# A change to a kernel

A Trainium2 kernel in raw Bass. Each change is traced through the code before it is run; then its result is given, and at the end why.

## The inputs

From the reference program:

~~~python
D_MODEL = 1024
BATCH = 1
SEQ = 512
DEPTH = 2
HEAD_DIM = 64
A_GROUPS = ((128, 1), (512, 4), (2048, 16))
A_HEADS_PER_GROUP = 4
A_N_GROUPS = len(A_GROUPS)
A_WIDTH = A_N_GROUPS * A_HEADS_PER_GROUP * HEAD_DIM
A_OUT = A_HEADS_PER_GROUP * HEAD_DIM
BLK = 128
B_CHUNK = 128
B_GROUPS = 4
B_WIDTH = 512
B_GROUP_DIM = B_WIDTH // B_GROUPS
C_WINDOWS = (2, 4, 8, 16)
C_GROUPS = len(C_WINDOWS)
C_WIDTH = 512
C_GROUP_DIM = C_WIDTH // C_GROUPS
N_BRANCH = 3
D_FF = 2816
EPS = 1e-6
Q_OFF = 0
K_OFF = Q_OFF + A_WIDTH
V_OFF = K_OFF + A_WIDTH
UB_OFF = V_OFF + A_WIDTH
VB_OFF = UB_OFF + B_WIDTH
C_OFF = VB_OFF + B_WIDTH
G_OFF = C_OFF + C_WIDTH
IN_WIDTH = G_OFF + N_BRANCH * D_MODEL
kernel_name = "hybrid_dilated_gmlp_pool_macaron"
_drawn_inputs = setup_inputs
def setup_inputs(seed: int = 0) -> dict:
    key = jax.random.key(seed)
    ks = jax.random.split(key, 32)
    f32 = jnp.float32
    nrm = lambda k, shape, fan_in: jax.random.normal(k, shape, f32) * (fan_in ** -0.5)
    gain = lambda k, shape: 1.0 + 0.05 * jax.random.normal(k, shape, f32)
    small = lambda k, shape: 0.01 * jax.random.normal(k, shape, f32)
    L = DEPTH
    return {
        "x": jax.random.normal(ks[0], (BATCH, SEQ, D_MODEL), f32),
        "ffn1_norm": gain(ks[1], (L, D_MODEL)),
        "ffn1_w_gate": nrm(ks[2], (L, D_MODEL, D_FF), D_MODEL),
        "ffn1_w_up": nrm(ks[3], (L, D_MODEL, D_FF), D_MODEL),
        "ffn1_w_down": nrm(ks[4], (L, D_FF, D_MODEL), D_FF),
        "mix_norm": gain(ks[5], (L, D_MODEL)),
        "w_in": nrm(ks[6], (L, D_MODEL, IN_WIDTH), D_MODEL),
        "b_gate": small(ks[7], (L, N_BRANCH * D_MODEL)),
        "b_ln_g": gain(ks[8], (L, B_WIDTH)),
        "b_ln_b": small(ks[9], (L, B_WIDTH)),
        "b_w_s": nrm(ks[10], (L, B_GROUPS, B_CHUNK, B_CHUNK), B_CHUNK),
        "b_b_s": gain(ks[11], (L, B_GROUPS, B_CHUNK)),
        "c_w": nrm(ks[12], (L, C_GROUPS, C_GROUP_DIM, C_GROUP_DIM), C_GROUP_DIM),
        "c_scale": gain(ks[13], (L, C_GROUPS, C_GROUP_DIM)),
        "w_proj_a": nrm(ks[14], (L, A_OUT, D_MODEL), A_OUT),
        "w_proj_b": nrm(ks[15], (L, B_WIDTH, D_MODEL), B_WIDTH),
        "w_proj_c": nrm(ks[16], (L, C_WIDTH, D_MODEL), C_WIDTH),
        "w_out": nrm(ks[17], (L, D_MODEL, D_MODEL), D_MODEL),
        "ffn2_norm": gain(ks[18], (L, D_MODEL)),
        "ffn2_w_gate": nrm(ks[19], (L, D_MODEL, D_FF), D_MODEL),
        "ffn2_w_up": nrm(ks[20], (L, D_MODEL, D_FF), D_MODEL),
        "ffn2_w_down": nrm(ks[21], (L, D_FF, D_MODEL), D_FF),
        "final_norm": gain(ks[22], (D_MODEL,)),
    }
def setup_inputs(seed=0):
    import zlib
    import numpy as np
    out = dict(_drawn_inputs(seed))
    spreads = {}
    factors = {'b_gate': 8.0,
     'b_ln_g': 4.196,
     'b_ln_b': 31.628,
     'b_b_s': 2.793,
     'c_scale': 2.969,
     'ffn2_norm': 3.483}
    for name, (base, spread) in spreads.items():
        noise = np.random.default_rng([zlib.crc32(name.encode()), seed]).standard_normal(out[name].shape)
        drawn = base * np.exp(spread * noise) if base else spread * noise
        out[name] = __import__('jax').numpy.asarray(drawn.astype(out[name].dtype))
    for name, factor in factors.items():
        out[name] = (out[name] * factor).astype(out[name].dtype)
    return out
~~~

## The kernel

This version passes the check below. Parts that the changes do not touch are left out, as marked.

~~~python
from contextlib import ExitStack, contextmanager
import concourse.bass as bass
from concourse import mybir
F32 = mybir.dt.float32
F32R = mybir.dt.float32r
BF16 = mybir.dt.bfloat16
I32 = mybir.dt.int32
ALU = mybir.AluOpType
ACT = mybir.ActivationFunctionType
P = 128
EPS = 1e-6
HEAD_DIM = 64
HEADS = 4
GROUPS = 3
WINDOW0 = 128
RES = 4
# ... lines 17 to 22 left out
class Count:
    def __init__(self, start=0):
        self.base, self.local, self.outer = start, 0, []
    def next(self, n=1):
        self.local += n
        return self.base + self.local
    def now(self, more=0):
        return self.base + (self.local + more)
# ... lines 31 to 46 left out
def trunk(nc, x, ffn1_norm, ffn1_w_gate, ffn1_w_up, ffn1_w_down, mix_norm, w_in, b_gate, b_ln_g,
# ... lines 48 to 63 left out
    ATT = HEADS * RES
    PAIRS = ATT // 2
    NEAR = 3 * P
    HQ = P // 2
    KEYS = NEAR + 2 * P
# ... lines 69 to 72 left out
    HALF = x.shape[1] // 2
    KH = KD // 2
# ... lines 75 to 80 left out
    with ExitStack() as ctx:
# ... lines 82 to 95 left out
        masks = at("masks", 110 * KB_, RES * KEYS, BF16)
        ident = at("ident", 116 * KB_, P)
        ones = at("ones", 116 * KB_ + 512, P)
        ones_r = at("ones_r", 115 * KB_, P, F32R)
        acc_hi = at("acc_hi", 178 * KB_, S, F32R)
# ... lines 101 to 103 left out
        M = 118 * KB_
        act_hi = at("act_hi", M, UNIT_K * S, F32R)
        act_lo = at("act_lo", M + 16 * KB_, UNIT_K * S, F32R)
        s_hi = at("s_hi", M + 32 * KB_, 7 * KH * HALF, F32R)
# ... lines 108 to 148 left out
        p_tile = [at(f"p_tile{s}", M + 36 * KB_ + s * 3 * KB_, KEYS) for s in range(2)]
        pT = [at("pT0", M + 42 * KB_, KEYS), at("pT1", M + 85 * KB_, KEYS)]
# ... lines 151 to 179 left out
        psum = [ctx.enter_context(nc.psum_tensor(f"psum{s}", [P, 2 * S], F32)) for s in range(2)]
        side = [ctx.enter_context(nc.psum_tensor(f"side{s}", [P, 2 * S], F32)) for s in range(2)]
        def sem(name):
            return ctx.enter_context(nc.semaphore(name))
# ... lines 184 to 206 left out
        side_evacuated = [sem(f"side_evacuated{s}") for s in range(2)]
# ... lines 208 to 236 left out
        pT_written = sem("pT_written")
        pT_made = sem("pT_made")
        head_done = sem("head_done")
        ya_hi_made = sem("ya_hi_made")
        head_made = sem("head_made")
        y_ready = sem("y_ready")
        gate_made = sem("gate_made")
        merged_made = sem("merged_made")
        merged_hi_made = sem("merged_hi_made")
        merged_ready = sem("merged_ready")
        dve_step = sem("dve_step")
        turned = sem("turned")
        out_made = [sem(f"out_made_{e}") for e in ("dve", "act")]
        loaded7 = [sem(f"loaded7_{i}") for i in range(3)]
        t_made = sem("t_made")
        p1_copied = sem("p1_copied")
        part_made = sem("part_made")
        product_done = sem("product_done")
        s_made = sem("s_made")
        s_hi_made = sem("s_hi_made")
# ... lines 257 to 264 stand in the diff
        SUMS_AT = D - P
        OUT_BANKS = (0, 2, 0, 1)
        def index7(n):
            return n - PART_AT[1 if n < PART_AT[2] else 2]
        def buffers7(n, s0):
            i = index7(n)
            return ((raw7, raw[1 - s0], raw[s0])[i % 3], (raw7_lo, raw_lo[1 - s0], raw_lo[s0])[i % 3],
                    t7_sum[s0][i % 3], t7_lo[s0][i % 3], (hi7_0, hi7_1[s0])[i % 2])
        def home_d(d, w):
            return w, w_hi[w] if d else hi_d, w_lo[w]
        def blocks(t):
            return t[:, :].rearrange("p (h k c n) -> p h k c n", h=2, k=KH, c=2)
        def tile7(t, at_col):
            return t[:, at_col:at_col + Q].rearrange("p (k n) -> p k n", n=P)
# ... lines 279 to 281 left out
        def _(sp):
# ... lines 283 to 290 left out
            for vec in (ffn1_norm, final_norm, mix_norm, ffn2_norm, b_gate, c_scale):
                if len(vec.shape) == 1:
                    src = vec.rearrange("(k p) -> k p", p=P)
                elif len(vec.shape) == 2:
# ... lines 295 to 317 left out
            def load_ffn(layer, w_gate, w_up, w_down, opened):
                s0 = 1 - load.slot if opened else load.slot
                g0 = counts["split_made"].now() - opened
# ... lines 321 to 395 left out
        def _(pool):
            def fill(t, c):
                nc.gpsimd.memset(t, c).then_inc(consts_made, 1)
            fill(ident[:, :], 0.0)
            fill(ones[:, :], 1.0)
            pool.wait_ge(consts_made, 2)
            nc.gpsimd.affine_select(out=ident[:, :], in_=ident[:, :], compare_op=ALU.not_equal, fill=1.0,
# ... lines 403 to 405 left out
            nc.gpsimd.memset(masks[:, NEAR + P:KEYS], MASKED).then_inc(mask_step, 1)
            n = 1
            for d in range(0, P, RES):
                m2 = masks[:, NEAR + P:KEYS]
# ... lines 410 to 414 left out
            for r in range(1, RES):
                nc.gpsimd.tensor_copy(masks[:, r * KEYS + NEAR + P:(r + 1) * KEYS], masks[:, NEAR + P:KEYS]).then_inc(mask_step, 1)
                n += 1
            for r in range(RES):
                near = masks[:, r * KEYS + P:r * KEYS + NEAR]
# ... lines 420 to 424 left out
                ends = masks[:, r * KEYS:r * KEYS + P]
# ... lines 426 to 430 left out
                m1 = masks[:, r * KEYS + NEAR:r * KEYS + NEAR + P]
# ... lines 432 to 435 left out
            for layer in range(DEPTH):
                pool.wait_ge(side_evacuated[1], 5 + layer * 4 + (2 * layer + 1) * (PART_PAIRS[2][1] - PART_PAIRS[1][0]))
# ... lines 438 to 440 left out
        def _(pe):
            counts = {k: Count() for k in ("ev0", "ev1", "sv0", "sv1", "h", "acc", "act", "w_sT", "pool_split",
                                           "vb", "p", "pT", "head", "y", "merged", "unit7", "s", "acc_split")}
            counts["unit"] = Count(2)
            pe_slot = [0]
            def begin(s):
                pe.wait_ge(evacuated[s], counts[f"ev{s}"].next())
                return psum[s]
            def begin_side(s):
                pe.wait_ge(side_evacuated[s], counts[f"sv{s}"].next())
                return side[s]
# ... lines 452 to 485 left out
            def norm_sums(by_token):
                pe.wait_ge(acc_ready, counts["acc"].next(1 + KD))
                o = begin_side(0)
                pe.wait_ge(acc_split, counts["acc_split"].next())
                nc.tensor.matmul(o[:, 0:S], ones_r[:, :], acc_hi[:, :], start=True, stop=False)
# ... lines 491 to 502 left out
            def product(o, col, x, w_h, w_l):
                for k in range(KH):
                    b = slice((x * KH + k) * HALF, (x * KH + k + 1) * HALF)
                    for n, (l, r) in enumerate(((w_h, s_hi), (w_h, s_lo), (w_l, s_hi))):
# ... lines 507 to 509 left out
            def unit7(n, s0):
                s = n % 2
                o, o2 = begin(s), begin_side(s)
                _, w_lo_, _, t, hi = buffers7(n, s0)
                m = counts["unit7"].now()
# ... lines 515 to 532 left out
            def ffn(opening):
# ... lines 534 to 537 left out
                for n in range(2, 2 * PART_PAIRS[0][1]):
                    o = begin_side(1) if opening and n == 2 else begin(n % 2)
# ... lines 540 to 558 left out
            def turn_in(d, o):
                pe.wait_ge(x_loaded[d], 16)
                for c in range(2):
                    for t in range(TILES):
                        a = d * (2 * S) + t * UNIT_N + c * P
                        mm = nc.tensor.transpose(o[:, c * S + t * P:c * S + (t + 1) * P], x_in[:, a:a + P], ident[:, :])
                mm.then_inc(turned, 1)
            def keep_running(n):
                for _ in range(n):
                    nc.tensor.transpose(psum[0][:, S:S + P], ident[:, :], ident[:, :])
            keep_running(14)
            turn_in(0, begin_side(0))
            pe.wait_ge(gains_loaded, 16)
            nc.tensor.transpose(psum[0][:, 0:GAINS], vectors[0:GAINS, :], ident[0:GAINS, 0:GAINS]).then_inc(vectors_turned, 1)
            keep_running(10)
            turn_in(1, begin_side(1))
# ... lines 575 to 577 left out
            for q in range(D_PAIRS):
                if q == 1:
                    turn_in(2, begin(1))
                elif q == 2:
                    turn_in(3, begin_side(0))
# ... lines 583 to 596 left out
            nc.tensor.transpose(begin_side(1)[:, 0:N_VEC], vectors[0:N_VEC, :], ident[0:N_VEC, 0:N_VEC]).then_inc(vectors_turned, 1)
            for layer in range(DEPTH):
# ... lines 599 to 602 left out
                pe.wait_ge(head_made, counts["head"].now(1))
                pe.wait_ge(params_loaded, 16 * 5 + layer * (16 * 5))
                o = begin_side(1)
                for g in range(KB):
                    mm = nc.tensor.transpose(o[:, g * P:(g + 1) * P], w_s[:, g * P:(g + 1) * P], ident[:, :])
# ... lines 608 to 610 left out
                def pool_out(s):
                    pe.wait_ge(pool_split, counts["pool_split"].next())
                    o = begin_side(s)
# ... lines 614 to 639 left out
                def mix_chunks(s):
                    o = begin_side(s)
# ... lines 642 to 648 left out
                def turn_values(u):
                    pe.wait_ge(evacuated[u % 2], counts[f"ev{u % 2}"].now(1))
                    o = begin_side(V_SIDES[u])
                    for r in range(RES):
                        for c in range(2):
                            mm = nc.tensor.transpose(o[:, r * UNIT_N + c * P:r * UNIT_N + (c + 1) * P],
                                                     vT[u][:, c * S + r * P:c * S + (r + 1) * P], ident[:, :])
# ... lines 656 to 675 left out
                counts["ev0"].next(PHASE // (3 * KD) - 1)
                stream = dict(at=0, w=None)
                def project_to(end):
                    for q in range(stream["at"], end):
                        h, k, n = q // (3 * KD), q // 3 % KD, q % 3
                        c = h % 2
                        if q % (3 * KD) == 0:
                            pe.wait_ge(evacuated[0], free + max(h - 1, 0))
                            if c == 0:
                                stream["w"] = unit()
                        whi, wlo = stream["w"]
                        l, r = ((whi, h_hi), (whi, h_lo), (wlo, h_hi))[n]
                        mm = nc.tensor.matmul(psum[0][:, c * S:(c + 1) * S], l[:, k * UNIT_N + c * P:k * UNIT_N + (c + 1) * P],
                                              r[:, k * S:(k + 1) * S], start=(k == 0 and n == 0), stop=(k == KD - 1 and n == 2))
                        if k == KD - 1 and n == 2:
                            mm.then_inc(half_done if c == 0 else unit_done, 1)
                    stream["at"] = end
                def score_pair(n):
                    jp, r = divmod(n, RES)
                    t = qk[jp]
                    outs = (begin_side(0), begin(1))
                    if n == RES:
                        pe.wait_ge(evacuated[0], free + 6)
                    q, k = r * P, GROUPS * S
                    for h, k0, k1, col in ((0, 0, NEAR, 0), (1, P, NEAR, P), (1, NEAR, S, 0)):
                        for b in range(2):
                            nc.tensor.matmul(outs[b][h * HQ:(h + 1) * HQ, col:col + k1 - k0],
                                             t[rows_of(b), q + h * HQ:q + (h + 1) * HQ], t[rows_of(b), k + k0:k + k1],
                                             start=True, stop=True)
                    for g in range(1, GROUPS):
                        q, k = g * S + r * P, (GROUPS + g) * S + r * P
                        col = NEAR + (g - 1) * P
                        for h in range(2):
                            for b in range(2):
                                mm = nc.tensor.matmul(outs[b][h * HQ:(h + 1) * HQ, col:col + P],
                                                      t[rows_of(b), q + h * HQ:q + (h + 1) * HQ], t[rows_of(b), k:k + P],
                                                      start=True, stop=True)
                                if g == GROUPS - 1 and h == 1:
                                    mm.then_inc((side_done[0], scored_b)[b], 1)
                def turn_pair(n):
                    pe.wait_ge(p_made, counts["p"].next())
                    if n == 0:
                        pe.wait_ge(side_evacuated[1], counts["sv1"].now(1))
                    for c in range(KEYS // P):
# ... lines 720 to 733 stand in the diff
                    for m, (g, t, c0, q0, q1) in enumerate(parts):
                        for b in range(2):
                            col = t * A_WIDTH + g * A_OUT + (2 * jp + b) * HEAD_DIM
                            mm = nc.tensor.matmul(side[1][rows_of(b), KEYS + q0:KEYS + q1], v[:, col:col + HEAD_DIM],
# ... lines 738 to 752 stand in the diff
                        pe.wait_ge(head_made, counts["head"].now(1))
                    columns(begin(0), unit(), ya_hi, ya_lo, range(KA), True, True).then_inc(unit_done, 1)
                    columns(begin(1), unit(), yc_hi, yc_lo, range(KB), True, True).then_inc(unit_done, 1)
                pe.wait_ge(y_ready, counts["y"].next(2))
                project(True)
                with rounds(pe, D_PAIRS - 1, counts, unit=6, ev0=3, ev1=3):
                    for s in (0, 1, 0):
                        columns(begin(s), unit(), h_hi, h_lo, range(KD), True, True).then_inc(unit_done, 1)
                    project()
                counts["merged"].next(D_PAIRS)
                def need_merged(k):
                    if k % 2 == 0:
                        pe.wait_ge(merged_ready, counts["merged"].now(k // 2 + 1 - D_PAIRS))
                for s in OUT_BANKS:
                    o = begin(s) if s < 2 else begin_side(0)
# ... lines 768 to 772 left out
            def turn(t, k0, k1):
                o = (side + psum)[t]
                for k in range(k0, k1):
                    mm = nc.tensor.transpose(o[:, k * P:(k + 1) * P], xT[:, k * S + t * P:k * S + (t + 1) * P], ident[:, :])
                return mm
            pe.wait_ge(h_ready, counts["h"].next(D_PAIRS - 1))
            for t in range(TILES):
                begin_side(t) if t < 2 else begin(t - 2)
                turn(t, 0, KD - 2)
            pe.wait_ge(acc_ready, counts["acc"].next(1 + KD))
            token_sums(psum[1], SUMS_AT).then_inc(sums_made, 1)
# ... lines 784 to 789 left out
        def _(act):
            counts = {k: Count(1) for k in ("ev0", "ev1", "se0", "se1")}
            counts |= {k: Count() for k in ("unit", "raw0", "raw1", "act", "sd0", "sd1", "ln", "yb", "neg",
                                            "pT_written", "head", "merged", "unit7", "l0", "l1", "l2", "t", "s")}
            slot = [0]
            def split(k=UNIT_K, n=UNIT_N, parts=1, home=None, before=0):
# ... lines 796 to 798 left out
                act.wait_ge(unit_done, counts["unit"].now(2 - before))
                nc.scalar.activation((home[0] if home else w_hi[s])[:, 0:k * n], raw[s][:, 0:k * n], ACT.Copy).then_inc(hi_made, 1)
            def taken(s):
                if s < 2:
                    act.wait_ge(evacuated[s], counts[f"ev{s}"].next())
                else:
                    act.wait_ge(side_evacuated[s - 2], counts[f"se{s - 2}"].next())
            norms = [0]
            def sum_hi():
                norms[0] += 1
                act.wait_ge(acc_ready, norms[0] * (1 + KD))
                nc.scalar.activation(acc_hi[:, :], acc[:, :], ACT.Copy).then_inc(acc_hi_made, 1)
            def input_hi(gain, d):
                for c in range(2):
                    a = bass.ds(d * (2 * S) + c * S, S)
                    mm = nc.scalar.activation(h_hi[:, a], xT[:, a], ACT.Copy,
# ... lines 815 to 833 left out
            def root(cols=None):
                counts["sd0"].next()
                act.wait_ge(side_evacuated[0], counts["se0"].next())
# ... lines 837 to 843 left out
            def ffn(layer, gain, last):
                g0 = counts["unit"].now()
                opening = layer == 0 and not last
                s0 = 1 - slot[0] if last else slot[0]
                def sums_hi(made, which):
                    act.wait_ge(s_made, counts["s"].now(made))
                    for q in which:
                        a = slice(q * KH * HALF, (q + 1) * KH * HALF)
                        nc.scalar.activation(s_hi[:, a], s_sum[:, a], ACT.Copy).then_inc(s_hi_made, 1)
                def silu():
                    nc.scalar.activation(gs[:, :], gs[:, :], ACT.Silu).then_inc(silu_made, 1)
                def inner(i):
# ... lines 856 to 865 left out
                    if opening and i == 1:
                        act.wait_ge(side_evacuated[1], counts["se1"].next())
# ... lines 868 to 875 left out
                def inner_hi(i):
                    act.wait_ge(act_made, counts["act"].next())
                    nc.scalar.activation(pair(act_hi, i), us[:, :], ACT.Copy).then_inc(act_hi_made, 1)
                def done(n):
                    act.wait_ge(unit_done, g0 + n + 3)
                def hi(dst, src):
                    nc.scalar.activation(dst, src, ACT.Copy).then_inc(hi_made, 1)
# ... lines 883 to 896 left out
                def up_hi(i):
# ... lines 898 to 900 left out
                    nc.scalar.activation(pair(act_hi, i), us[:, :], ACT.Copy).then_inc(act_hi_made, 1)
                def split_d(k, d):
                    r, w, _ = home_d(d, slot[0])
                    slot[0] = 1 - slot[0]
                    if d == 1:
                        act.wait_ge(loaded7[0], counts["l0"].next(16))
                    else:
                        act.wait_ge(raw_loaded[r], counts[f"raw{r}"].next(16))
                    act.wait_ge(unit_done, counts["unit"].now(2))
# ... lines 910 to 914 left out
                for b, (p0, p1) in enumerate(PART_PAIRS):
                    n0, k = PART_AT[b], 2 * (p1 - p0)
                    if b > 0:
                        for n in range(n0, n0 + k):
                            m = counts["unit7"].now()
# ... lines 920 to 924 left out
                            elif n % 2:
                                counts["ev0"].next()
                                act.wait_ge(side_evacuated[0], counts["se0"].next())
# ... lines 928 to 931 left out
                            nc.scalar.activation(p1_copy, side[n % 2][:, S:S + HALF], ACT.Copy).then_inc(p1_copied, 1)
# ... lines 933 to 946 left out
                    for d in range(D_PAIRS):
# ... lines 948 to 952 left out
                        elif not final:
# ... lines 954 to 956 left out
                        elif not last or layer < DEPTH - 1:
# ... lines 958 to 961 left out
                        elif last and layer == DEPTH - 1:
# ... lines 963 to 973 left out
            nc.scalar.activation(ones_r[:, :], ones[:, :], ACT.Copy)
            def first_weights(q):
                a = slice(q * 2 * UNIT_N, (q + 1) * 2 * UNIT_N)
                act.wait_ge(first_loaded[q], 16)
                nc.scalar.activation(w_hi[0][:, a], raw[0][:, a], ACT.Copy).then_inc(first_hi, 1)
            first_weights(0)
            act.wait_ge(vectors_turned, 1)
            nc.scalar.activation(table[:, 0:GAINS], psum[0][:, 0:GAINS], ACT.Copy).then_inc(table_made, 1)
            act.wait_ge(table_made, 1)
            X_IN = (side[0], side[1], psum[1], side[0])
            def first_input(d, c):
                if c == 0:
                    act.wait_ge(turned, d + 1)
                nc.scalar.activation(h_hi[:, (2 * d + c) * S:(2 * d + c + 1) * S], X_IN[d][:, c * S:(c + 1) * S], ACT.Copy,
                                     scale=table[:, T_FFN1 + 2 * d + c:T_FFN1 + 2 * d + c + 1]).then_inc(first_h_hi, 1)
            def keep(d, taken_):
                act.wait_ge(first_h, 2 * d + 2)
                nc.scalar.activation(pair(xT, d), X_IN[d][:, :], ACT.Copy).then_inc(taken_, 1)
# ... lines 992 to 1005 left out
            keep(1, side_evacuated[1])
            keep(3, side_evacuated[0])
# ... lines 1008 to 1011 left out
            nc.scalar.activation(table[:, GAINS:N_VEC], side[1][:, GAINS:N_VEC], ACT.Copy).then_inc(side_evacuated[1], 1)
            act.wait_ge(side_evacuated[1], counts["se1"].next())
            for layer in range(DEPTH):
# ... lines 1015 to 1024 left out
                nc.scalar.activation(cw_hi[:, :], cw[:, :], ACT.Copy).then_inc(cw_hi_made, 1)
# ... lines 1026 to 1028 left out
                nc.scalar.activation(w_sT[:, :], side[1][:, 0:KB * P], ACT.Copy).then_inc(side_evacuated[1], 1)
                step()
                counts["ev1"].next()
                def pool_sums_hi(s):
                    act.wait_ge(pooled, layer * 4 + 2 * s + 2)
                    nc.scalar.activation(c_hi[:, 2 * s * S:2 * (s + 1) * S].rearrange("p (c s) -> p c s", s=S),
                                         c_pad[:, 2 * s * CP:2 * (s + 1) * CP].rearrange("p (c s) -> p c s", s=CP)[:, :, PAD:CP],
                                         ACT.Copy).then_inc(pool_hi_made, 1)
                def pool_hi(s):
                    act.wait_ge(side_done[s], counts[f"sd{s}"].next())
                    if s == 0:
                        counts["se0"].next()
                    for c in range(2):
                        g = 2 * s + c
                        mm = nc.scalar.activation(yc_hi[:, g * S:(g + 1) * S], side[s][:, c * S:(c + 1) * S], ACT.Copy,
# ... lines 1044 to 1049 left out
                for u in range(2):
                    act.wait_ge(evacuated[u], counts[f"ev{u}"].next())
                    nc.scalar.activation(pair(ub, u), pair(ub, u), ACT.Gelu).then_inc(gelu_made, 1)
                    pool_hi(u)
# ... lines 1054 to 1056 left out
                for u in range(2):
                    if u == 0:
                        step(home=third_home, before=1)
                    act.wait_ge(unit_done, counts["unit"].now(1 + u))
                    for t in range(2 * u, 2 * u + 2):
                        mm = nc.scalar.activation(vb[:, t * BW:(t + 1) * BW], psum[u][:, (t % 2) * BW:(t % 2 + 1) * BW], ACT.Gelu,
# ... lines 1063 to 1065 left out
                def gating_hi(s):
                    act.wait_ge(yb_made, counts["yb"].next())
                    nc.scalar.activation(pair(yb_hi, s), gs[:, :], ACT.Copy).then_inc(yb_hi_made, 1)
                act.wait_ge(ln_var_made, counts["ln"].next())
                nc.scalar.activation(ln_rs, ln_rs, ACT.Sqrt).then_inc(ln_std_made, 1)
                def take_values(u):
                    s = V_SIDES[u]
                    act.wait_ge(side_done[s], counts[f"sd{s}"].next())
                    nc.scalar.activation(
                        v[:, :].rearrange("p (r n) -> p r n", r=RES)[:, :, u * UNIT_N:(u + 1) * UNIT_N],
                        side[s][:, :].rearrange("p (r n) -> p r n", r=RES), ACT.Copy).then_inc(side_evacuated[s], 1)
                    if s == 0:
                        counts["se0"].next()
                for u in range(GROUPS):
                    step(parts=1 if u < GROUPS - 1 else 2)
                    counts[f"ev{u % 2}"].next()
                take_values(0)
                counts["sd0"].next()
                counts["se0"].next()
                gating_hi(0)
                step(parts=2)
                counts["ev1"].next()
                take_values(1)
                gating_hi(1)
                step(n=P)
                counts["ev0"].next()
                take_values(2)
                step(n=P)
# ... lines 1094 to 1100 stand in the diff
                    act.wait_ge(head_done, counts["head"].next(2))
                    dst = ya_hi[:, jp * S:(jp + 1) * S].rearrange("p (i r) -> p r i", r=RES)[:, r, :]
                    nc.scalar.activation(dst, side[1][:, KEYS:KEYS + P], ACT.Copy).then_inc(ya_hi_made, 1)
                def sigmoids(g, s, col):
                    act.wait_ge(evacuated[s], counts[f"ev{s}"].next())
                    for c in range(2):
                        mm = nc.scalar.activation(gate[g][:, c * S:(c + 1) * S], gate[g][:, c * S:(c + 1) * S], ACT.Sigmoid,
                                                  bias=table[:, bass.ds(col + (g * KD + c), 1)])
                    mm.then_inc(gate_made, 1)
                def exponential(b):
                    act.wait_ge(neg_max_made, counts["neg"].next())
# ... lines 1112 to 1129 stand in the diff
                        step()
                    for b in range(2):
                        exponential(b)
                    if n in (2, 3):
# ... lines 1134 to 1143 stand in the diff
                    step(KA)
                    sigmoids(2, 0, col)
                    step(KB)
                    step()
                    counts["ev1"].next(2)
                    counts["ev0"].next()
                    act.wait_ge(merged_made, counts["merged"].next())
                    nc.scalar.activation(pair(m_hi, d), gate[0][:, :], ACT.Copy).then_inc(merged_hi_made, 1)
                project(0, bias_col)
                with rounds(act, D_PAIRS - 1, counts, unit=6, raw0=48, raw1=48, ev0=3, ev1=3, merged=1) as i:
                    col = bias_col + i * 2 + 2
                    for g in range(3):
                        step(KB if g == 2 else UNIT_K)
                        if g < 2:
# ... lines 1158 to 1161 left out
                    residual(layer * KD + T_FFN2, d, s)
                ffn(layer, layer * KD + (T_FFN1 + KD), True)
            act.wait_ge(evacuated[1], counts["ev1"].next())
            nc.scalar.activation(norm_cols, norm_cols, ACT.Sqrt).then_inc(std_made, 1)
            act.wait_ge(rstd_made, 1 + 3 * DEPTH)
            for n, (t, c0, c1) in enumerate(OUT_ACT):
                act.wait_ge(turned, D_PAIRS + t + 1)
                nc.scalar.activation(x_out[:, t * D + c0:t * D + c1], (side + psum)[t][:, c0:c1], ACT.Copy,
                                     scale=norm_cols[:, t:t + 1]).then_inc(out_made[1], 1)
                act.wait_ge(out_made[1], n + 1)
                act.dma_start(out[0, t * P:(t + 1) * P, c0:c1], x_out[:, t * D + c0:t * D + c1]).then_inc(stored, 16)
        @block.vector
        def _(dve):
# ... lines 1175 to 1181 stand in the diff
                ins.then_inc(side_evacuated[s], 1)
                return counts[f"se{s}"].next()
            def chain(ins):
                ins.then_inc(dve_step, 1)
                dve.wait_ge(dve_step, counts["step"].next())
            def split(k=UNIT_K, n=UNIT_N, home=None):
                s = slot[0]
                slot[0] = 1 - s
                dve.wait_ge(hi_made, counts["hi"].next())
                a = slice(0, k * n)
                hi, lo = home or (w_hi[s], w_lo[s])
                nc.vector.tensor_tensor(lo[:, a], raw[s][:, a], hi[:, a].bitcast(F32), ALU.subtract).then_inc(split_made, 1)
            def step(k=UNIT_K, n=UNIT_N):
# ... lines 1195 to 1204 left out
            def scaled(dst, s):
                return nc.vector.tensor_tensor(dst, two(psum[s][:, :]), rstd2, ALU.mult)
# ... lines 1207 to 1212 left out
            def sum_lo():
                dve.wait_ge(acc_hi_made, counts["acc_hi"].next())
                nc.vector.tensor_tensor(acc_lo[:, :], acc[:, :], acc_hi[:, :].bitcast(F32), ALU.subtract).then_inc(acc_split, 1)
            def last_residual(scale, d, s):
                if d == D_PAIRS - 1:
                    for c in range(2):
# ... lines 1219 to 1222 left out
                        x_, src = xT[:, (2 * d + c) * S:(2 * d + c + 1) * S], psum[s][:, c * S:(c + 1) * S]
# ... lines 1224 to 1227 left out
                    for c in range(2):
                        dve.wait_ge(sq_made, counts["sq"].next())
                        dve.wait_ge(acc_ready, counts["acc"].now())
# ... lines 1231 to 1239 left out
            def take(scale, d, s):
                x_, src = pair(xT, d), (psum + side)[s][:, :]
# ... lines 1242 to 1248 left out
                else:
                    v_ = side_out(s - 2, i_)
                    dve.wait_ge(side_evacuated[s - 2], v_)
# ... lines 1252 to 1258 left out
            def add_squares(sq):
                dve.wait_ge(sq_made, counts["sq"].next())
                for c in range(2):
                    dve.wait_ge(acc_ready, counts["acc"].now())
# ... lines 1263 to 1267 left out
            def inverse_root(by_token):
                dve.wait_ge(side_done[0], counts["side0"].next())
                if by_token:
                    nc.vector.tensor_scalar(norm_cols, side[0][:, S:S + TILES], 1.0 / D, EPS, ALU.mult, ALU.add)
                side_out(0, nc.vector.tensor_scalar(rstd[:, :], side[0][:, 0:S], 1.0 / D, EPS, ALU.mult, ALU.add))
# ... lines 1273 to 1277 left out
            def ffn(layer, own, gain, last):
                g0 = counts["unit"].now()
# ... lines 1280 to 1297 left out
                def sums_lo(which):
                    for q in which:
                        dve.wait_ge(s_hi_made, counts["s_hi"].next())
                        a = slice(q * KH * HALF, (q + 1) * KH * HALF)
                        i_ = nc.vector.tensor_tensor(s_lo[:, a], s_sum[:, a], s_hi[:, a].bitcast(F32), ALU.subtract)
                    return i_
                def while_up(i):
                    if i == 1:
                        normalise_input(range(KH))
                    elif i == 2:
# ... lines 1308 to 1317 left out
                def inner(i):
# ... lines 1319 to 1327 left out
                    if opening and i == 1:
                        side_out(1, nc.vector.tensor_tensor(two(gs[:, :]), two(side[1][:, :]), rstd2, ALU.mult))
# ... lines 1330 to 1372 left out
                def split_d(k, d):
# ... lines 1374 to 1379 left out
                    if d == 1:
                        counts["l0"].next(16)
# ... lines 1382 to 1385 left out
                def unit7(b, n, n0, k, pending):
                    s = n % 2
                    m = counts["unit7"].now()
# ... lines 1389 to 1396 left out
                    chain(nc.vector.tensor_tensor(wide[:, :].rearrange("p (q t) -> p q t", t=HALF)[:, 0:3 + 4 * s:2 + 4 * s, :],
                                                  two_halves(psum[s][:, 0:S]), twice(p1_copy), ALU.add))
# ... lines 1399 to 1401 left out
                    chain(nc.vector.tensor_tensor(two_halves(u34[:, :]), two_halves(psum[s][:, S:2 * S]), twice(u2), ALU.add))
                    evac(s, nc.vector.tensor_tensor(dst[:, 3 * HALF:], psum[s][:, 3 * HALF:], u34[:, 0:HALF], ALU.add))
# ... lines 1404 to 1408 left out
                    v_ = side_out(s, nc.vector.tensor_tensor(dst[:, HALF:3 * HALF], side[s][:, 0:S], u34[:, :], ALU.add))
                    if s == 1:
                        dve.wait_ge(side_evacuated[1], v_)
# ... lines 1412 to 1415 left out
                for b, (p0, p1) in enumerate(PART_PAIRS):
# ... lines 1417 to 1426 left out
                    for d in range(D_PAIRS):
# ... lines 1428 to 1430 left out
                        elif not final:
                            lo_first(n0 + k + D_PAIRS)
                            lo_rest(n0 + k + D_PAIRS)
                        elif not last or layer < DEPTH - 1:
# ... lines 1435 to 1439 left out
                        elif b == 0 and d == 1:
                            sums_lo(HI_ORDER[2:5])
                        elif b == 0 and d == 2:
# ... lines 1443 to 1449 left out
                        elif last and layer == DEPTH - 1:
# ... lines 1451 to 1457 left out
            for s_, n in ((evacuated[0], 1), (evacuated[1], 1), (side_evacuated[0], 1), (side_evacuated[1], 1),
                          (split_made, 2), (unit_done, 2), (head_made, 1)):
# ... lines 1460 to 1464 left out
            X_IN = (side[0], side[1], psum[1], side[0])
# ... lines 1466 to 1479 left out
            side_out(0, nc.vector.tensor_copy(pair(xT, 0), side[0][:, :]))
# ... lines 1481 to 1491 left out
            counts["se0"].next()
# ... lines 1493 to 1503 left out
            for layer in range(DEPTH):
# ... lines 1505 to 1519 left out
                def pool_sums_lo(s):
                    dve.wait_ge(pool_hi_made, counts["pool_hi"].next())
# ... lines 1522 to 1526 left out
                def yc_lo_part(s):
                    dve.wait_ge(yc_hi_made, counts["yc_hi"].next())
                    for c in range(2):
                        g = 2 * s + c
                        i_ = nc.vector.scalar_tensor_tensor(yc_lo[:, g * S:(g + 1) * S], side[s][:, c * S:(c + 1) * S],
# ... lines 1532 to 1553 left out
                for u in range(2):
# ... lines 1555 to 1565 left out
                    counts[f"side{u}"].next()
# ... lines 1567 to 1570 left out
                for u in range(2):
                    dve.wait_ge(evacuated[u], counts[f"ev{u}"].now())
# ... lines 1573 to 1593 left out
                def gating(s):
                    dve.wait_ge(side_done[s], counts[f"side{s}"].next())
# ... lines 1596 to 1598 left out
                    v_ = side_out(s, nc.vector.tensor_tensor(
                        g4, side[s][:, :].rearrange("p (g b t) -> p g b t", g=2, t=CHUNK),
                        bias_s[:, 2 * s * CHUNK:2 * (s + 1) * CHUNK].rearrange("p (g t) -> p g t", t=CHUNK)
                        .unsqueeze(2).broadcast_to([P, 2, TILES, CHUNK]), ALU.add))
                    dve.wait_ge(side_evacuated[s], v_)
# ... lines 1604 to 1609 left out
                def take_values(u):
# ... lines 1611 to 1613 left out
                    for c in range(2):
                        i_ = nc.vector.tensor_tensor(
                            vT[u][:, c * S:(c + 1) * S].rearrange("p (r i) -> p i r", r=RES),
                            psum[u % 2][:, c * S:(c + 1) * S].rearrange("p (i r) -> p i r", r=RES), rstd_i, ALU.mult)
                    evac(u % 2, i_)
                for u in range(GROUPS):
                    if u > 0:
                        split()
                    if u == 2:
                        gating(0)
                        counts["side0"].next(2)
                        counts["se0"].next(2)
# ... lines 1626 to 1629 left out
                def take_qk(jp, chunk, s, c):
                    if chunk == GROUPS:
                        return nc.vector.tensor_tensor(qk[jp][:, chunk * S:(chunk + 1) * S], psum[s][:, c * S:(c + 1) * S],
                                                       rstd[:, :], ALU.mult)
                    d_ = qk[jp][:, chunk * S:(chunk + 1) * S].rearrange("p (r i) -> p i r", r=RES)
                    s_ = psum[s][:, c * S:(c + 1) * S].rearrange("p (i r) -> p i r", r=RES)
# ... lines 1636 to 1648 left out
                def head_lo(n):
                    jp, r = divmod(n, RES)
                    dve.wait_ge(ya_hi_made, counts["head"].next())
                    a = slice(jp * S, (jp + 1) * S)
                    nc.vector.tensor_tensor(ya_lo[:, a].rearrange("p (i r) -> p r i", r=RES)[:, r, :],
                                            side[1][:, KEYS:KEYS + P],
                                            ya_hi[:, a].rearrange("p (i r) -> p r i", r=RES)[:, r, :].bitcast(F32),
                                            ALU.subtract).then_inc(head_made, 1)
                def masked_max(n, b, scored):
                    r = n % RES
                    return nc.vector.tensor_tensor_reduce(
                        p_tile[b][:, :], scored[:, 0:KEYS], masks[:, r * KEYS:(r + 1) * KEYS],
                        1.0, 3 * MASKED, ALU.add, ALU.max, row_max[:, b:b + 1])
                def negate(b):
                    nc.vector.tensor_scalar(neg_max[:, b:b + 1], row_max[:, b:b + 1], -1.0, None,
# ... lines 1664 to 1674 stand in the diff
                    dve.wait_ge(evacuated[1], v_)
                    negate(1)
                def normalise(b):
                    dve.wait_ge(exp_made, counts["exp"].next())
                    chain(nc.vector.reciprocal(row_inv[:, b:b + 1], row_sum[:, b:b + 1]))
                    nc.vector.tensor_scalar(p_tile[b][:, :], p_tile[b][:, :], row_inv[:, b:b + 1], None,
                                            ALU.mult).then_inc(p_made, 1)
                def take_gate(g, s):
                    evac(s, scaled(two(gate[g][:, :]), s))
                dve.wait_ge(mask_step, MASK_STEPS)
                def take_half(h):
                    m, c = divmod(h, 2)
                    if c == 0:
                        dve.wait_ge(half_done, counts["half"].next())
                    else:
                        done()
                    if m < 3:
                        evac(0, take_qk(1, QK_UNITS[m][c], 0, c))
                    else:
# ... lines 1694 to 1702 stand in the diff
                        take_half((0, 2, 3, 5)[n])
# ... lines 1704 to 1718 stand in the diff
                    dve.wait_ge(gate_made, counts["gate"].next(2))
                    evac(1, nc.vector.tensor_tensor(gate[1][:, :], gate[1][:, :], psum[1][:, :], ALU.mult))
                    step(KB)
                    v_ = evac(0, nc.vector.tensor_tensor(gate[0][:, :], gate[0][:, :], psum[0][:, :], ALU.mult))
                    split()
                    dve.wait_ge(evacuated[0], v_)
                    chain(nc.vector.tensor_tensor(gate[0][:, :], gate[0][:, :], gate[1][:, :], ALU.add))
                    done()
                    dve.wait_ge(gate_made, counts["gate"].next())
                    v_ = evac(1, nc.vector.tensor_tensor(gate[2][:, :], gate[2][:, :], psum[1][:, :], ALU.mult))
                    dve.wait_ge(evacuated[1], v_)
                    nc.vector.tensor_tensor(gate[0][:, :], gate[0][:, :], gate[2][:, :], ALU.add).then_inc(merged_made, 1)
                    dve.wait_ge(merged_hi_made, counts["merged"].next())
# ... lines 1732 to 1734 left out
                with rounds(dve, D_PAIRS - 1, counts, unit=6, hi=6, ev0=3, ev1=3, step=1, gate=3, merged=1) as i:
                    for g in range(3):
                        step(KB if g == 2 else UNIT_K)
                        if g == 0:
                            dve.wait_ge(merged_ready, counts["merged"].now())
# ... lines 1740 to 1747 left out
            evac(1, nc.vector.tensor_scalar(norm_cols[:, 0:TILES], psum[1][:, SUMS_AT:SUMS_AT + TILES], 1.0 / D, EPS, ALU.mult, ALU.add))
# ... lines 1749 to 1751 left out
            for t, c0, c1 in OUT_DVE:
                dve.wait_ge(turned, D_PAIRS + t + 1)
                nc.vector.tensor_scalar(x_out[:, t * D + c0:t * D + c1], (side + psum)[t][:, c0:c1], norm_cols[:, t:t + 1],
# ... lines 1755 to 1769 left out
    shape = inputs["x"].shape
# ... lines 1771 to 1774 left out
~~~

## The check

Each version is built for the chip and then run in the instruction-level simulator with its race detector on. The run must end, and the outputs must be finite and agree with the reference within bounds. A version can fail by a data race, a semaphore race, a deadlock, NaN or inf, wrong values, a read of memory that it has not written, or a refusal by the build. The simulator fills memory that was never written with NaN and refuses most reads of bytes that still belong to an earlier tile.

## Change 1, to the kernel above

~~~diff
--- before.py
+++ after.py
@@ -257,8 +257,8 @@
         s_ready = sem("s_ready")
         block = ctx.enter_context(nc.Block())
         PHASE = 6 * 2 * 3 * KD
-        SCORES_AT = (10, 48, 86, 124, 162, 194, 226, 258)
-        TURNS_AT = (38, 76, 114, 152, 185, 217, 249, 281)
+        GROUPS_AT = (10, 48, 82, 122, 162, 194, 220, 245, 270, PHASE)
+        TURNED_B = KEYS
         MASK_STEPS = 1 + P // RES + (RES - 1) + 6 * RES
         OUT_DVE = ((0, 0, D // 2), (0, D // 2, D), (2, 0, D), (3, 0, D // 2))
         OUT_ACT = ((1, 0, D // 2), (1, D // 2, D), (3, D // 2, D))
@@ -720,14 +720,13 @@
                         mm = nc.tensor.transpose(side[1][:, c * P:(c + 1) * P], p_tile[0][:, c * P:(c + 1) * P], ident[:, :])
                     mm.then_inc(pT_written, 1)
                     pe.wait_ge(p_made, counts["p"].next())
-                    o = begin_side(0)
                     for c in range(KEYS // P):
-                        mm = nc.tensor.transpose(o[:, c * P:(c + 1) * P], p_tile[1][:, c * P:(c + 1) * P], ident[:, :])
+                        o, at_ = (side[0], TURNED_B + c * P) if c < 3 else (psum[1], TURNED_B + (c - 3) * P)
+                        mm = nc.tensor.transpose(o[:, at_:at_ + P], p_tile[1][:, c * P:(c + 1) * P], ident[:, :])
                     mm.then_inc(pT_written, 1)
                 def value_pair(n):
                     jp, r = divmod(n, RES)
-                    pe.wait_ge(pT_made, counts["pT"].next())
-                    pe.wait_ge(side_evacuated[0], counts["sv0"].now(1 if n == PAIRS - 1 else 0))
+                    pe.wait_ge(pT_made, counts["pT"].next(2))
                     pe.wait_ge(head_made, counts["head"].next())
                     parts = ((0, 1, P, 0, P), (0, 2, 2 * P, 0, P), (0, 0, 0, 0, HQ), (0, 3, HQ, HQ, P),
                              (1, r, NEAR, 0, P), (2, r, NEAR + P, 0, P))
@@ -738,15 +737,16 @@
                                                   pT[b][:, c0:c0 + q1 - q0], start=(m == 0), stop=(m == len(parts) - 1))
                             if m == len(parts) - 1:
                                 mm.then_inc(head_done, 1)
-                for n in range(PAIRS):
-                    project_to(SCORES_AT[n])
-                    score_pair(n)
-                    if n > 0:
-                        value_pair(n - 1)
-                    project_to(TURNS_AT[n])
-                    turn_pair(n)
-                project_to(PHASE)
-                value_pair(PAIRS - 1)
+                for n in range(PAIRS + 2):
+                    project_to(GROUPS_AT[n])
+                    if n > 1:
+                        value_pair(n - 2)
+                    if n < PAIRS:
+                        score_pair(n)
+                    if 0 < n <= PAIRS:
+                        if n > 1:
+                            pe.wait_ge(head_made, counts["head"].now(1))
+                        turn_pair(n - 1)
                 def project(last_head=False):
                     columns(begin(1), unit(), yb_hi, yb_lo, range(KB), True, True).then_inc(unit_done, 1)
                     if last_head:
@@ -1094,7 +1094,7 @@
                 step(parts=2)
                 counts["ev1"].next()
                 counts["sd0"].next(PAIRS)
-                counts["se0"].next(ATT)
+                counts["se0"].next(PAIRS)
                 counts["sd1"].next()
                 def head_hi(n):
                     jp, r = divmod(n, RES)
@@ -1112,18 +1112,20 @@
                     nc.scalar.activation(p_tile[b][:, :], p_tile[b][:, :], ACT.Exp, bias=neg_max[:, b:b + 1],
                                          accum_out=row_sum[:, b:b + 1]).then_inc(exp_made, 1)
                 def take_turned():
-                    act.wait_ge(pT_written, counts["pT_written"].next())
+                    act.wait_ge(pT_written, counts["pT_written"].next(2))
+                    nc.scalar.activation(pT[1][:, 0:3 * P], side[0][:, TURNED_B:TURNED_B + 3 * P], ACT.Copy)
+                    nc.scalar.activation(pT[1][:, 3 * P:KEYS], psum[1][:, TURNED_B:TURNED_B + 2 * P], ACT.Copy).then_inc(pT_made, 1)
                     nc.scalar.activation(pT[0][:, :], side[1][:, 0:KEYS], ACT.Copy).then_inc(pT_made, 1)
-                    act.wait_ge(pT_written, counts["pT_written"].next())
-                    nc.scalar.activation(pT[1][:, :], side[0][:, 0:KEYS], ACT.Copy).then_inc(side_evacuated[0], 1)
                 bias_col = T_BGATE + layer * (3 * KD)
                 counts["ev0"].next(6)
                 counts["ev1"].next(PAIRS)
                 for n in range(PAIRS):
                     if n == 0:
                         step(parts=2)
+                    if n > 1:
+                        head_hi(n - 2)
                     if n > 0:
-                        head_hi(n - 1)
+                        take_turned()
                     if n == 1:
                         step(parts=2)
                     if n == 5:
@@ -1134,10 +1136,11 @@
                         step()
                     if n == 6:
                         step(KB)
-                    take_turned()
                     if n in (5, 6):
                         counts["ev0"].next()
                         sigmoids(n - 5, 0, bias_col)
+                head_hi(PAIRS - 2)
+                take_turned()
                 head_hi(PAIRS - 1)
                 counts["ev0"].next()
                 def project(d, col):
@@ -1175,7 +1178,7 @@
             counts = {k: Count() for k in ("unit", "hi", "step", "h_hi", "sq", "acc", "side0", "side1", "std", "rstd",
                                            "silu", "act_hi", "gelu", "ln_std", "yc_hi", "yb_hi", "exp",
                                            "head", "gate", "merged", "pooled", "y", "half", "scored_b", "unit7",
-                                           "l0", "l1", "l2", "s_hi", "t", "acc_hi", "pool_hi")}
+                                           "l0", "l1", "l2", "s_hi", "t", "acc_hi", "pool_hi", "pT")}
             counts |= {k: Count(1) for k in ("ev0", "ev1", "se0", "se1")}
             slot = [0]
             def side_out(s, ins):
@@ -1664,11 +1667,12 @@
                                             ALU.mult).then_inc(neg_max_made, 1)
                 def score_max(n):
                     dve.wait_ge(side_done[0], counts["side0"].next())
+                    if n > 0:
+                        dve.wait_ge(pT_made, counts["pT"].next(2) - 1)
                     nc.vector.memset(small[:, 126:127], 0.0)
                     v_ = side_out(0, masked_max(n, 0, side[0]))
                     dve.wait_ge(side_evacuated[0], v_)
                     negate(0)
-                    counts["se0"].next()
                     dve.wait_ge(scored_b, counts["scored_b"].next())
                     nc.vector.memset(small[:, 126:127], 0.0)
                     v_ = evac(1, masked_max(n, 1, psum[1]))
@@ -1694,9 +1698,9 @@
                         evac(0, nc.vector.tensor_tensor(gate[m - 3][:, c * S:(c + 1) * S], psum[0][:, c * S:(c + 1) * S],
                                                         rstd[:, :], ALU.mult))
                 for n in range(PAIRS):
+                    if n > 1:
+                        head_lo(n - 2)
                     score_max(n)
-                    if n > 0:
-                        head_lo(n - 1)
                     normalise(0)
                     normalise(1)
                     if n < 4:
@@ -1704,15 +1708,20 @@
                         split()
                         if n in (0, 2):
                             take_half((1, None, 4)[n])
-                    elif n in (4, 7):
-                        take_half(6 if n == 4 else 10)
-                        take_half(7 if n == 4 else 11)
+                    elif n == 4:
+                        take_half(6)
+                        take_half(7)
+                    elif n == 7:
+                        take_half(10)
                     elif n == 5:
                         split()
                         take_half(8)
                     else:
                         take_half(9)
                         split(KB)
+                counts["pT"].next(2)
+                head_lo(PAIRS - 2)
+                take_half(11)
                 head_lo(PAIRS - 1)
                 def project(d):
                     step(KA)
~~~

### Trace

1. The diff, in order.
- `SCORES_AT` and `TURNS_AT` become `GROUPS_AT`, ten bounds on psum[0] projection work. `TURNED_B = KEYS` = 384+256 = 640.
- `turn_pair`: the second head's five transposes go to side[0][640:1024] and psum[1][640:896], with no `begin_side(0)`.
- `value_pair`: waits for two `pT_made` per pair and drops the side_evacuated[0] wait.
- PE loop: value(n-2), score(n), turn(n-1), with an added `head_made` wait.
- ACT: se0 advances by 8 instead of 16. `take_turned` waits for two `pT_written`, makes three copies and raises `pT_made` twice. `head_hi` lags by two pairs.
- DVE: new count "pT", a new wait in `score_max`, one `se0` count dropped, `head_lo` lags by two, and half 11 moves after the loop.

2. Bounds and banks. Each PSUM tensor is 1024 fp32, two 512-column banks. side[0] gets 640+3*128=1024, ending exactly at its end; psum[1] gets 640..895. Scores take columns 0..639, so scores and turned data share bank 1 without sharing bytes. The Trainium skill's PSUM page makes any two engines in one bank × quadrant a collision, so disjoint columns are not enough. Every pair of accesses there needs an order.

3. Does PE's turn(n-1) collide with DVE reading scores n? PE issues score(n), then turn(n-1). DVE for n>0 waits `counts["pT"].next(2) - 1`: 1 at n=1, 7 at n=4, 13 at n=7. The odd increment of pair n-1 sits on ACT's psum[1] copy, behind the side[0] copy on a strict FIFO queue, and ACT first waited for `pT_written` = 2n. Hence both the turns and ACT's reads of the two shared banks precede `masked_max(n, ...)`. That line also guards p_tile[0] and p_tile[1], which DVE overwrites there and the turns read.

4. Does turn(n-1) meet DVE's reading of scores n-1? Score(n) precedes it and waits `begin_side(0)` and `begin(1)`, raised by that reading. At group 8 no score is issued. Turn(7) then relies on `p_made`; its second-head transposes follow `normalise(1)`, which follows both masked_max instructions through negation and Exp. Ordered.

5. Can score(n+1) overwrite or collide with turned data n-1? It waits for DVE's evacuation of scores n, and that evacuation had waited for ACT's copies. Its `start=True` in bank 1 clears bits, not data, and no accumulation is open in that bank. The value accumulation is in side[1] and the projections are in psum[0], so neither loses its bits.

6. side[1]: turn A writes 0..639, the head output is 640..767, sharing bank 1. At n=2, value(0) makes the head; ACT `head_hi(0)` then DVE `head_lo(0)` read it. PE waits `counts["head"].now(1)`: value(0) used 1, so the wait is 2, meaning the initial increment plus head_lo(0). Turn(1) follows. At n=8 the value is 8, head_lo(6). For n=1 no head exists, and `turn_pair` keeps its side_evacuated[1] wait. ACT's pT[0] copy must precede the next head write: value(n-2) waits for pT_made 2(n-1), whose even increment is on that copy.

7. Is pT rewritten while still being read? take_turned(n-1) follows `head_hi(n-2)`, which waits two `head_done`, one per head and each on the last matmul. PE completes in program order. After the loop `head_hi(PAIRS - 2)` guards the last rewrite. pT[1] is filled by slices 0:384 and 384:640, all of it, in fp32 as before.

8. Counts. `pT_made`: 16 per layer; PE 8*2, DVE 7*2 plus the trailing 2. `pT_written`: 16, ACT 8*2. side_evacuated[0]: only DVE's eight `side_out`; PE has eight begin_side(0), ACT `next(PAIRS)`, DVE eight. head: eight values and eight head_lo. p: 16 on both sides. Later begin_side(0) and begin(1) come after value(7), which waited pT_made 16, so dropping ACT's evacuation increment leaves the last reads ordered.

9. Can the groups deadlock on halves? Half h covers q=24h..24h+23, and its start waits for h-1 evacuations. DVE takes halves 0,1 | 2 | 3,4 | 5 | 6,7 | 8 | 9 | 10, then 11.
- Group 1 (to 48): halves 0 and 1 finish; score(1), turn(0). DVE trip 0 can end.
- Group 2 (to 82): half 2 ends at 71; q=72 needs half 1. Turn(1) needs head_lo(0), at the start of trip 2, and trip 1 wants only half 2. Closes.
- Group 3 (to 122): q=96 needs half 2; q=120 needs half 3, taken in trip 2, whose score_max(2) wants turn(1) from group 2. Half 4 ends at 119, so trip 2 ends and head_lo(1) frees turn(2).
- Group 4 (to 162): half 5 ends at 143; score(4)'s `free + 6` is met in trip 3.
- Group 5 (to 194): q=192 needs half 6, trip 4, behind turn(3) of group 4. Half 7 ends at 191.
- Groups 6, 7, 8 (220, 245, 270): halves 8, 9, 10 end at 215, 239, 263, each before the turn that needs the next head_lo. q=264 needs half 9, trip 6.
- After the loop, head_lo(6) precedes half 11. The reverse would block turn(7), hence value(7) but not half 11; as written nothing blocks.

10. ACT against this. Its visible steps fall at trips 0, 1, 5 before Exp and at 6 after; the step calls hidden at 1115 to 1129 and after `if n in (2, 3):` are taken from context. Six steps match six DVE splits: projection weights 1..5, then KB. Weight 2 needs q=47 finished, group 1; weight 5 needs q=191, before turn(4), which ACT has already consumed; KB needs q=239, in group 7, reached without any further ACT work of trip 6. `sigmoids` at trip 5 waits for halves through 7, from DVE trip 4; at trip 6 through half 9, whose last matmuls come in group 7 before score(7). DVE reaches half 9 after the trip's Exp, already issued by ACT. No cycle.

11. Does `take_half(6)` into gate[0] now precede the value pass of pair 3, formerly finished by then? It does: only head_lo(2) precedes it. That matters only if gate[0] shares bytes with v or pT; pT is at M+42 and M+85 KiB, while the gate placement is in left-out lines. v is also read by value(7) after the gate[1] writes in both orders, so v is not visibly recycled. The layout cannot be settled further.

12. Operands: fp32 PE transposes into PSUM and ACT PSUM reads into SBUF are legal. No GpSimd or DMA access to PSUM appears.

13. Weighing: no fault followed from the printed lines. The riskiest access is turned data in bank 1 beside live scores; DVE's `pT` wait before `masked_max` closes it. The residual risk is hidden aliasing and the hidden step lines. A pass is forecast.

Verdict before the run: it passes the check (chance of passing: 86 in 100).

### Result

The version passed the check. It also gave the right result on a Trainium2 chip.

## Why change 1 passed

A near version failed with a data race:

~~~text
PsumBankConflict: PSUM bank conflict (core 0): DVE READ(side0) and the earlier PE WRITE(side0) both use PSUM bank 5, partitions 0-31, and nothing orders them: the earlier instruction is PE instruction #2949 and engine DVE is only synchronized with PE instructions through #2946.
Prior Instruction I-4034 :  PE Matmult out=[dt.float32@side0_set+896:[[1024, 128], [1, 128]]] in=[dt.float32@ident_62_set:[[128, 128], [1, 128]], dt.float32@p_tile1_124_set+256:[[640, 128], [1, 128]]] start_tensor_calc=True stop_tensor_calc=True is_transpose=True tile_size=(128, 128) tile_position=(0, 0) 
[cut]
~~~

From that version to this one (the hunks that bear on the fault; 6 others are left out):

~~~diff
--- before.py
+++ after.py
@@ -1111,9 +1113,8 @@
                                          accum_out=row_sum[:, b:b + 1]).then_inc(exp_made, 1)
                 def take_turned():
-                    act.wait_ge(pT_written, counts["pT_written"].next())
-                    nc.scalar.activation(pT[0][:, :], side[1][:, 0:KEYS], ACT.Copy).then_inc(pT_made, 1)
-                    act.wait_ge(pT_written, counts["pT_written"].next())
+                    act.wait_ge(pT_written, counts["pT_written"].next(2))
                     nc.scalar.activation(pT[1][:, 0:3 * P], side[0][:, TURNED_B:TURNED_B + 3 * P], ACT.Copy)
                     nc.scalar.activation(pT[1][:, 3 * P:KEYS], psum[1][:, TURNED_B:TURNED_B + 2 * P], ACT.Copy).then_inc(pT_made, 1)
+                    nc.scalar.activation(pT[0][:, :], side[1][:, 0:KEYS], ACT.Copy).then_inc(pT_made, 1)
                 bias_col = T_BGATE + layer * (3 * KD)
                 counts["ev0"].next(6)
@@ -1668,11 +1669,9 @@
                     dve.wait_ge(side_done[0], counts["side0"].next())
                     if n > 0:
-                        dve.wait_ge(pT_written, counts["pT_written"].next())
+                        dve.wait_ge(pT_made, counts["pT"].next(2) - 1)
                     nc.vector.memset(small[:, 126:127], 0.0)
                     v_ = side_out(0, masked_max(n, 0, side[0]))
                     dve.wait_ge(side_evacuated[0], v_)
                     negate(0)
-                    if n > 0:
-                        dve.wait_ge(pT_written, counts["pT_written"].next())
                     dve.wait_ge(scored_b, counts["scored_b"].next())
                     nc.vector.memset(small[:, 126:127], 0.0)
~~~

The place most open to breakage is the second bank of side[0]. `masked_max(n, 0, side[0])` reads columns 0 to 639, while `turn_pair(n - 1)`, issued after `score_pair(n)`, writes columns 640 to 1023. The columns are disjoint, but 512 to 1023 is one bank.

The Trainium skill's PSUM page decides the rule: two engines must be kept apart per bank and quadrant, whatever the addresses.

`dve.wait_ge(pT_made, counts["pT"].next(2) - 1)` orders them. Its odd value is raised by ACT's psum[1] copy, which stands behind the side[0] copy. Both follow `pT_written` advanced by 2, so both heads' transposes are complete.

The near version waited for one `pT_written` before the side[0] read, and for the second only after `negate(0)`. The first increment covers only the side[1] transposes. The message names a PE write at side0+896, which is `TURNED_B + 2 * P`, the third second-head transpose. PE #2949 lies three past #2946. Likely #2946 is the last side[1] transpose, which carries the increment.

Even both `pT_written` increments would not by themselves order DVE's score reads against ACT's copies out of the shared banks. The wait on `pT_made` does, and it also makes `begin_side(0)` and `begin(1)` safe for the next scores. That variant was not run.

The trace in hindsight. The forecast was right. Step 3 decided it: the odd `pT_made` value orders both PE's transposes and ACT's reads before DVE's score reads; 1, 7 and 13 recount correctly.

Step 9 is false in "hence value(7) but not half 11". Half 11 is q 264 to 287, and q 270 to 287 are issued after turn(7), so taking half 11 before head_lo(6) would form a cycle. The printed order avoids it.

Step 10 is false in calling step calls hidden: the diff prints lines 1115 to 1129 and the `step()` under `if n in (2, 3):`, so all six calls, at trips 0, 1 and 5 before Exp and at 2, 3 and 6 after, can be read. Step 11 rested on the left-out gate placement. The pass settles that for the simulator's run, and the chip run gave the right result.

To carry over. When turned data is packed into unused columns of a score buffer's PSUM bank, check that the other engine's reads of that bank wait for the last transpose into it and for the copies out of it, since an increment after only the first head's transposes does not cover the second's.
